# A change to a kernel

A Trainium2 kernel in Tile. Each change is traced through the code before it is run; then its result is given, and at the end why.

## The inputs

From the reference program:

~~~python
D_MODEL = 1024
BATCH = 1
SEQ = 256
DEPTH = 2
N_META = 16
BLOCK = 128
N_PAD = BLOCK - N_META
FOX_HEADS = 8
FOX_HEAD_DIM = D_MODEL // 16
FOX_WIDTH = FOX_HEADS * FOX_HEAD_DIM
GLA_HEADS = 4
GLA_WIDTH = D_MODEL // 2
GLA_DV = GLA_WIDTH // GLA_HEADS
GLA_DK = GLA_DV // 2
GLA_KWIDTH = GLA_HEADS * GLA_DK
GLA_GATE_RANK = 16
GLA_GATE_TEMP = 16.0
D_FF = ((8 * D_MODEL // 3 + 127) // 128) * 128
RMS_EPS = 1e-6
SPLIT_SIZES = (FOX_WIDTH, FOX_WIDTH, FOX_WIDTH, FOX_HEADS, GLA_KWIDTH, GLA_KWIDTH, GLA_WIDTH, GLA_GATE_RANK, GLA_WIDTH, D_MODEL, D_MODEL)
N_IN = 3 * FOX_WIDTH + FOX_HEADS + 2 * GLA_KWIDTH + 2 * GLA_WIDTH + GLA_GATE_RANK + 2 * D_MODEL
N_A_LAYERS = DEPTH // 2
N_B_LAYERS = DEPTH - N_A_LAYERS
MEM_TOKENS = 256
D_FF_2 = 2816
HEAD_DIM = 64
MEM_HEADS = 4
MEM_WIDTH = MEM_HEADS * HEAD_DIM
MLSTM_HEADS = 4
MLSTM_HEAD_DIM = 192
MLSTM_WIDTH = MLSTM_HEADS * MLSTM_HEAD_DIM
MLSTM_CHUNK = 128
CONV_WIDTH = 4
HEADS_PER_GROUP = 4
NUM_BUCKETS = 32
def setup_inputs(seed=0):
    out = dict(first_inputs(seed))
    for name, value in second_inputs(seed + 1).items():
        if name != "x":
            out[name + "_2"] = value
    return out
def setup_inputs(seed=0):
    import zlib
    import numpy as np
    out = dict(_drawn_inputs(seed))
    spreads = {}
    factors = {'g_gla_out': 2.799,
     'g_pre_ffn2': 3.656,
     'g_post_ffn2': 5.236,
     'ffn1_norm_2': 8.0,
     'ffn2_norm_2': 8.0,
     'mix_norm_2': 7.617,
     'mem_norm_2': 8.0,
     'mem_q_norm_2': 8.0,
     'mem_k_norm_2': 8.0,
     'a_h_norm_2': 41.966,
     'b_q_norm_2': 42.457,
     'kv_norm_2': 33.094,
     'kv_k_norm_2': 37.492,
     'rel_bias_2': 50.829}
    for name, (base, spread) in spreads.items():
        noise = np.random.default_rng([zlib.crc32(name.encode()), seed]).standard_normal(out[name].shape)
        drawn = base * np.exp(spread * noise) if base else spread * noise
        out[name] = __import__('jax').numpy.asarray(drawn.astype(out[name].dtype))
    for name, factor in factors.items():
        out[name] = (out[name] * factor).astype(out[name].dtype)
    return out
~~~

## The kernel

This version passes the check below. Parts that the changes do not touch are left out, as marked.

~~~python
import math
from contextlib import ExitStack
import numpy as np
import concourse.bass as bass
import concourse.tile as tile
from concourse import mybir
F32 = mybir.dt.float32
I32 = mybir.dt.int32
F32R = mybir.dt.float32r
AF = mybir.ActivationFunctionType
ALU = mybir.AluOpType
AX = mybir.AxisListType
D = 1024
KT = D // 128
SEQ = 256
META = 16
TM = META + SEQ
DFF = 2816
KF = DFF // 128
EPS = 1e-6
NEG = -1e30
LEVELS = (64, 32, 16, 8, 4, 2, 1)
DIL = ((128, 1), (512, 4), (2048, 16))
NB = 32
MAXD = 2048
HK = 383
CST = {"ident": (0, 128), "cmask": (128, 272), "tmask": (400, 128), "b64": (528, 2), "s192": (530, 24), "col": (554, 4)}
NCST = 558
GAINS = [(n, 2 * KT) for n in ("g_pre_ffn1", "g_post_ffn1", "g_pre_mix", "g_post_mix", "g_pre_ffn2", "g_post_ffn2")]
GAINS += [("g_gla_out", 8), ("b_alpha", 4), ("a_h_norm_2", 6), ("kv_norm_2", KT)]
GAINS += [(n, 2 * KT) for n in ("ffn1_norm_2", "ffn2_norm_2", "mix_norm_2", "mem_norm_2")] + [("a_conv_2", 48)]
HALF = [("mem_q_norm_2", 2), ("mem_k_norm_2", 2), ("b_q_norm_2", 1), ("kv_k_norm_2", 1)]
GCOL, NGAIN = {}, 0
# ... lines 34 to 38 left out
def laid_out(inputs):
    f = lambda a: np.ascontiguousarray(a)
    out = {n: f(inputs[n]) for n in INS}
    out["xT"] = f(np.concatenate([inputs["meta_tokens"], inputs["x"][0]]).T)
    out["memT"] = f(np.asarray(inputs["mem_2"])[0].T)
    cols = [np.reshape(inputs[n], (-1, 128)).T for n, _ in GAINS]
    cols += [np.tile(np.reshape(inputs[n], (-1, 64)).T, (2, 1)) for n, _ in HALF]
    out["gains"] = f(np.concatenate(cols, axis=1))
    return out
def t5_bucket(dist):
    e = NB // 2
    d_f = np.maximum(dist, 1).astype(np.float32)
    large = e + (np.log(d_f / np.float32(e)) / np.float32(math.log(MAXD / e)) * np.float32(NB - e)).astype(np.int32)
    large = np.minimum(large, NB - 1)
    return np.where(dist < e, dist, large)
# ... lines 54 to 84 left out
class Norm:
    def __init__(self, kern, T, gain=None, tag="x", ahead=0):
        self.kern, self.T, self.gain, self.tag, self.ahead = kern, T, gain, tag, ahead
        self.x, self.sum, self.n, self.rb, self.later, self.last = [None] * KT, None, 0, None, [], []
    def pair(self, k):
        return self.kern.pair(self.tag, self.T)
    def add(self, k, h):
        self.scaled(k, h)
        self.add_square(h)
    def scaled(self, k, h):
        kern, nc = self.kern, self.kern.nc
        g = kern.gain(self.gain, k)
        hi, lo = self.x[k] = self.pair(k)
        nc.scalar.activation(out=hi, in_=h, func=AF.Copy, scale=g)
        nc.vector.scalar_tensor_tensor(out=lo, in0=h, scalar=g, in1=hi.bitcast(F32), op0=ALU.mult, op1=ALU.subtract)
    def add_square(self, h):
        kern, nc = self.kern, self.kern.nc
        q = kern.square(h, self.T)
        self.n += 1
        if self.n > KT - self.ahead:
            self.last.append(q)
        elif self.n == 1:
            self.sum = q
        else:
            nc.vector.tensor_add(out=self.sum, in0=self.sum, in1=q)
    def raw(self):
# ... lines 111 to 113 left out
        bl = kern.blocks(self.T)
        p = kern.ps("pd")
        for j, t in enumerate((self.sum, *self.last)):
            for i, b in enumerate(bl):
                o = 96 if j and b == 144 else 0
                kern.mm(p[o:128, i:i + 1], t[:, b + o:b + 128], kern.col[:, 0:1], j == 0 and i == 0, j == len(self.last))
        r = kern.rstd_of(p[:, 0:len(bl)], len(bl))
        p = kern.ps("pd")[:, 0:self.T]
        kern.rows_to_bc(r, self.T, p)
        return p
    def r(self):
        if self.rb is None:
            p = self.raw()
            self.rb = self.kern.t("rb", [128, TM], 2)[:, 0:self.T]
            self.kern.nc.scalar.copy(out=self.rb, in_=p)
        return self.rb
PSUM = {"ps": 2, "pa": 2, "pb": 2, "pd": 2}
PAIRS = {"x": 8, "hid": 22, "r": 2}
SINGLES = {"h": 20, "t": 6, "u": 6, "uq": 2}
ROOM = {"av": (2048, 3), "ag": (2048, 3), "al": (2048, 2), "ak": (2048, 2), "fs": (1664, 2), "ft": (1536, 2),
        "fm": (2048, 1), "big": (8192, 2)}
class Kern:
    def __init__(self, ctx, tc, a, out, upto=99):
        self.tc, self.nc, self.a, self.out, self.upto = tc, tc.nc, a, out, upto
        pool = lambda name, bufs=1, **kw: ctx.enter_context(tc.tile_pool(name=name, bufs=bufs, **kw))
        self.wp = pool("wp", 2)
        self.hp = pool("hp", 4)
        self.cp = pool("cp")
        self.sp = pool("sp")
        self.tp = pool("tp", 2)
        self.pp = pool("pp", space=bass.MemoryType.PSUM)
        self.dp = pool("dp", 1, space=bass.MemoryType.DRAM)
        self.n = 0
        self.fill, self.block = False, 1
    def nm(self, s):
        self.n += 1
        return f"{s}_{self.n}"
    def ps(self, tag):
        return self.pp.tile([128, 512], F32, tag=tag, bufs=PSUM[tag], name=self.nm(tag))
    def pair(self, tag, T, dtype=F32R):
        t = self.sp.tile([128, 2, TM], dtype, tag=tag, bufs=PAIRS[tag], name=self.nm(tag))
        return t[:, 0, 0:T], t[:, 1, 0:T]
    def wide(self, tag, *shape):
        t = self.sp.tile([128, 2 * TM], F32, tag=tag, bufs=PAIRS[tag], name=self.nm(tag))
        return self.cut(t, shape)
    def s(self, tag, T=TM, p=128):
        return self.sp.tile([128, TM], F32, tag=tag, bufs=SINGLES[tag], name=self.nm(tag))[0:p, 0:T]
    def room(self, tag, *shape):
        size, bufs = ROOM[tag]
        return self.cut(self.sp.tile([128, size // 4], F32, tag=tag, bufs=bufs, name=self.nm(tag)), shape)
    def cut(self, t, shape):
        t = t[0:shape[0], 0:math.prod(shape[1:])]
        if len(shape) > 2:
            ax = "abc"[:len(shape) - 1]
            t = t.rearrange(f"p ({' '.join(ax)}) -> p {' '.join(ax)}", **dict(zip(ax, shape[1:])))
        return t
    def t(self, tag, shape, bufs=2, dtype=F32):
        return self.tp.tile(list(shape), dtype, tag=tag, bufs=bufs, name=self.nm(tag))
    def c(self, tag, shape, dtype=F32):
        return self.cp.tile(list(shape), dtype, tag=tag, name=tag)
    def wtile(self):
        return self.wp.tile([128, 2048], F32, tag="w", name=self.nm("w"))
    def load(self, w, k0, kn, c0, cw, dst=None):
        if dst is None:
            dst = self.wtile()[:, 0:kn * cw].rearrange("p (k c) -> p k c", k=kn)
        self.nc.sync.dma_start(out=dst, in_=w[k0 * 128:(k0 + kn) * 128, c0:c0 + cw].rearrange("(k p) c -> p k c", p=128))
        return dst
    def split_w(self, w, big=False, eng=None):
        k = w.shape[1]
        if big:
            t = self.room("big", 128, 2, KT, 128)[:, :, 0:k].bitcast(F32R)
            hi, lo = t[:, 0], t[:, 1]
        else:
            hi, lo = (self.hp.tile([128, KT, 128], F32R, tag=t, name=self.nm(t))[:, 0:k, :] for t in ("wh", "wl"))
        self.nc.scalar.copy(out=hi, in_=w)
        (eng or self.nc.vector).tensor_sub(out=lo, in0=w, in1=hi.bitcast(F32))
        return hi, lo
    def split(self, x, tag, flip=False):
        hi, lo = self.pair(tag, x.shape[1])
        v = u = lambda t: t
        if flip:
            u = lambda t: t.rearrange("p (b t) -> p b t", b=2)
            v = lambda t: u(t)[:, :, ::-1]
        self.nc.scalar.copy(out=v(hi), in_=u(x))
        self.nc.vector.tensor_sub(out=v(lo), in0=u(x), in1=v(hi.bitcast(F32)))
        return hi, lo
    def mm(self, ps, lhsT, rhs, start, stop):
        self.nc.tensor.matmul(ps, lhsT, rhs, start=start, stop=stop, skip_group_check=True)
    def rows(self, x):
        hi, lo = (t[0:x.shape[0]] for t in self.pair("r", x.shape[1]))
        self.nc.scalar.copy(out=hi, in_=x)
        self.nc.vector.tensor_sub(out=lo, in0=x, in1=hi.bitcast(F32))
        return hi, lo
    def row(self, n, i, m=128):
        return self.one[0:n, i:i + 1].to_broadcast([n, m])
    def spread(self, ps, sel, rows, cut, start, stop):
        hi, lo = rows
        self.mm(ps, sel, hi[:, cut], start, False)
        self.mm(ps, sel, lo[:, cut], False, stop)
    def mm3(self, ps, w, k, x, start, stop):
        (wh, wl), (xh, xl) = w, x
        self.mm(ps, wh[:, k, :], xh, start, False)
        self.mm(ps, wh[:, k, :], xl, False, False)
        self.mm(ps, wl[:, k, :], xh, False, stop)
    def tr(self, ps, x):
        p = x.shape[0]
        self.nc.tensor.transpose(ps, x, self.ident[0:p, 0:p])
    def linear(self, w, c0, nm, x, T, evac, first=False, big=True, tags=(), order=None):
        K = len(x)
        step = 2048 // (K * 128)
        wt = [None]
        def get(m):
            if m % step == 0:
                wt[0] = self.load(w, 0, K, c0 + m * 128, min(step, nm - m) * 128)
            return wt[0][:, :, m % step * 128:(m % step + 1) * 128]
        self.tiles(range(nm), get, x, T, evac, first, big, tags, order)
    def tiles(self, todo, get, x, T, evac, first=False, big=True, tags=(), order=None):
        K, n = len(x), 0
        if first:
            n = min(4, len(todo))
            ws = [self.split_w(get(m), big and i > 1, self.nc.gpsimd if i > 1 and self.block == 1 else None) for i, m in enumerate(todo[:n])]
            order = order or range(K)
            pss = [self.ps((("ps", "pa") if first is True else first)[i // 2])[:, 0:T] for i in range(n)]
            for k in order:
                for i in range(n):
                    self.mm3(pss[i], ws[i], k, x[k], k == order[0], k == order[-1])
            for i in range(n):
                evac(todo[i], pss[i])
        for i, m in enumerate(todo[n:]):
            with self.tc.high_priority(offset=200 if self.fill else 0):
                w = self.split_w(get(m), eng=self.nc.gpsimd if first and i < 2 else None)
            p = self.ps((tags + ("ps",) * len(todo))[i])[:, 0:T]
            for k in range(K):
                self.mm3(p, w, k, x[k], k == 0, k == K - 1)
            with self.tc.high_priority(offset=200 if self.fill else 0):
                evac(m, p)
    def small(self, parts, x, T):
        ws = self.wtile()[:, 0:KT * 128].rearrange("p (k c) -> p k c", k=KT)
        self.nc.gpsimd.memset(ws, 0.0)
        for c, ap in parts:
            n = ap.shape[1]
            self.nc.sync.dma_start(out=ws[:, :, c:c + n], in_=ap.rearrange("(k p) c -> p k c", p=128))
        w = self.split_w(ws)
        p = self.ps("ps")[:, 0:T]
        for k in range(KT):
            self.mm3(p, w, k, x[k], k == 0, k == KT - 1)
        return p
    def blocks(self, T):
        return [0, 128] if T == 256 else [0, 128, 144]
    def rsqrt(self, v, n):
        nc = self.nc
        t = lambda: self.t("rq", [128, 32], 6)[:, 0:n]
        stt = lambda o, i0, c, i1, op0: nc.vector.scalar_tensor_tensor(out=o, in0=i0, scalar=c, in1=i1, op0=op0, op1=ALU.mult)
        i = self.t("ri", [128, 32], 2, I32)[:, 0:n]
        nc.vector.tensor_scalar(out=i, in0=v.bitcast(I32), scalar1=-0.5, scalar2=float(0x5F1FFFF9), op0=ALU.mult, op1=ALU.add)
# ... lines 269 to 280 left out
    def rstd_of(self, p, n):
        v = self.t("rv", [128, 32], 2)[:, 0:n]
        self.nc.vector.tensor_scalar_add(v, p, EPS)
        return self.rsqrt(v, n)
    def rows_to_bc(self, r, T, ps):
        for i, b in enumerate(self.blocks(T)):
            o = 96 if b == 144 else 0
            self.nc.tensor.transpose(ps[:, b + o:b + 128], r[o:128, i:i + 1].to_broadcast([128 - o, 128]), self.ident[o:128, o:128])
    def square(self, x, T):
        q = self.s("t", T)
        self.nc.scalar.activation(out=q, in_=x, func=AF.Square)
        return q
    def gain(self, name, k):
        o = GCOL[name] + k
        return self.gains[:, o:o + 1]
    def times(self, y, ps, r, scale=None):
        r = r()
        if scale is None:
            self.nc.vector.tensor_mul(out=y, in0=ps, in1=r)
        else:
            self.nc.vector.scalar_tensor_tensor(out=y, in0=ps, scalar=scale, in1=r, op0=ALU.mult, op1=ALU.mult)
        return y
    def gate_up(self):
        return self.wtile().rearrange("p (k j c) -> p k j c", k=KT, j=2)
    def ffn(self, n, wg, wu, wd, T, evac, big=True, then=None, start=None):
        nc = self.nc
        x, r = n.x, n.r
        hid = [None] * KF
        pair = {}
        def done(i, p):
            m = i // 2
            pair[i % 2] = p
            if i % 2:
                g = self.times(self.s("t", T), pair[0], r)
                nc.scalar.activation(out=g, in_=g, func=AF.Silu)
                u = self.times(self.s("t", T), p, r)
                nc.vector.tensor_mul(out=u, in0=u, in1=g)
                hid[m] = self.split(u, "hid")
        wt = [None]
        def get(i):
            if i % 2 == 0:
                c0 = i // 2 * 128
                if start and i == 0:
                    wt[0] = start
                else:
                    wt[0] = self.gate_up()
                    self.load(wg, 0, KT, c0, 128, wt[0][:, :, 0, :])
                    self.load(wu, 0, KT, c0, 128, wt[0][:, :, 1, :])
            return wt[0][:, :, i % 2, :]
        self.tiles(range(2 * KF), get, x, T, done, start is None, big, ("pb", "pb"))
        for q in range(4):
            pss = [self.ps("ps")[:, 0:T] for _ in range(2)]
# ... lines 333 to 338 left out
            for m in range(2):
                evac(q * 2 + m, pss[m])
            if then and q < 2:
                then(q)
    def post(self, h, T, gname, half, gain):
        nc = self.nc
        ys, ny = [None] * KT, Norm(self, T, ahead=1)
        def evac(m, p):
            ny.add_square(p)
            ys[m] = self.s("h", T)
            nc.scalar.activation(out=ys[m], in_=p, func=AF.Copy, scale=self.gain(gname, m))
        def finish():
            r = ny.raw()
            new, n = [], Norm(self, T, gain)
            for k in range(KT):
                y = ys[k]
                if half:
                    nc.vector.scalar_tensor_tensor(out=y, in0=y, scalar=0.5, in1=r, op0=ALU.mult, op1=ALU.mult)
                else:
                    nc.vector.tensor_mul(out=y, in0=y, in1=r)
                nc.vector.tensor_add(out=y, in0=y, in1=h[k])
# ... lines 360 to 363 left out
        return evac, finish
    def resid(self, h, T, scale, gain):
        new, n = [None] * KT, Norm(self, T, gain)
        def evac(m, p):
            y = self.s("h", T)
            if scale == 1.0:
                self.nc.vector.tensor_add(out=y, in0=p, in1=h[m])
            else:
                self.nc.vector.scalar_tensor_tensor(out=y, in0=p, scalar=scale, in1=h[m], op0=ALU.mult, op1=ALU.add)
            new[m] = y
            if gain:
                n.add(m, y)
        return evac, new, n
# ... lines 377 to 400 left out
    def setup_late(self):
# ... lines 402 to 412 left out
        nc.vector.tensor_scalar_mul(self.bq, self.gain("b_q_norm_2", 0), 0.125)
    def to_tokens(self, xT, blocks, tag="av"):
        outs = []
        for b, n in blocks:
            p = self.ps("pb")
            w = len(xT) * 128
            for f, x in enumerate(xT):
                self.tr(p[0:n, f * 128:(f + 1) * 128], x[:, b:b + n])
            o = self.room(tag, 128, w)
            self.nc.vector.tensor_copy(out=o[0:n], in_=p[0:n, 0:w])
            outs.append(o[0:n])
        return outs
    def log_sig(self, *ze):
        nc = self.nc
        for z, e in ze:
            nc.vector.scalar_tensor_tensor(out=e, in0=z, scalar=-1.0, in1=z, op0=ALU.mult, op1=ALU.min)
            nc.scalar.activation(out=e, in_=e, func=AF.Exp)
        for z, e in ze:
            nc.scalar.activation(out=e, in_=e, func=AF.Ln, bias=1.0)
            nc.vector.scalar_tensor_tensor(out=e, in0=z, scalar=0.0, in1=e, op0=ALU.min, op1=ALU.subtract)
# ... lines 433 to 436 left out
            p = self.ps("pa")[0:META, 0:64].rearrange("q (h k) -> q h k", h=4)
# ... lines 438 to 450 left out
        p = self.ps("pb")
# ... lines 452 to 456 left out
    def fox(self, q, k, v, ncum, full):
        nc = self.nc
        vm, v0, v1 = self.to_tokens(v, ((0, META), (META, 128), (META + 128, 128)))
        T = TM if full else SEQ
# ... lines 461 to 471 left out
                p = self.ps("pa")
# ... lines 473 to 490 left out
                pt = self.ps("pb")
# ... lines 492 to 498 left out
                pm = self.ps("pb")[0:META, 0:128]
# ... lines 500 to 502 left out
            po = self.ps("pb")
# ... lines 504 to 528 left out
    def gla(self, q, k, la, full):
        nc = self.nc
        xo = META if full else 0
        two = lambda t: t.rearrange("p f x -> p (f x)")
# ... lines 533 to 548 left out
            p = self.ps("pd").rearrange("p (b f t) -> p b f t", b=2, f=2)
# ... lines 550 to 556 left out
                p = self.ps("pd")[0:META, 0:32].rearrange("p (f t) -> p f t", f=2)
# ... lines 558 to 560 left out
        E = AF.Exp
# ... lines 562 to 572 left out
            p = self.ps("pd")[0:META].rearrange("p (f t) -> p f t", f=2)
# ... lines 574 to 586 left out
            p = self.ps("pd")[:, 0:256].rearrange("p (f t) -> p f t", f=2)
# ... lines 588 to 596 left out
                p = self.ps("pd")[:, 0:256].rearrange("p (b f t) -> p b f t", b=2, f=2)
# ... lines 598 to 607 left out
                    p = self.ps("pd")[0:META, 0:16].rearrange("p (f t) -> p f t", f=2)
# ... lines 609 to 612 left out
    def gla_out(self, l, att, atm, v, gr, full):
        nc = self.nc
        T = TM if full else SEQ
# ... lines 616 to 618 left out
        ms = self.ps("pd")[:, 0:4 * len(bl)].rearrange("p (h b) -> p h b", h=4)
        os_ = []
        for h in range(4):
            hc = slice(h * 128, (h + 1) * 128)
            p = self.ps("pa")[:, 0:T]
# ... lines 624 to 633 left out
            os_.append(o)
        r = self.rstd_of(ms.rearrange("p h b -> p (h b)"), 4 * len(bl))
        outs = []
        for h in range(4):
            p = self.ps("pd")[:, 0:T]
            self.rows_to_bc(r[:, h * len(bl):(h + 1) * len(bl)], T, p)
            o = os_[h]
            nc.vector.scalar_tensor_tensor(out=o, in0=o, scalar=self.gain("g_gla_out", 4 * l + h), in1=p, op0=ALU.mult, op1=ALU.mult)
            nc.vector.tensor_mul(out=o, in0=o, in1=gr[h][:, 0:T])
            outs.append(self.split(o, "hid"))
        return outs
    def mixer1(self, l, h, n, full, gain):
        nc, a = self.nc, self.a
        x, r = n.x, n.r
        w = a["w_in"][l]
        xo = 0 if full else META
        T = TM - xo
        xs, rs = [(hi[:, xo:TM], lo[:, xo:TM]) for hi, lo in x], lambda: r()[:, xo:TM]
        def take(c0, dst, all_tokens=False, scale=None, func=None, first=False, tags=()):
            xx, rr, tt = (x, r, TM) if all_tokens else (xs, rs, T)
            def evac(m, p):
                y = self.times(dst[m][:, 0:tt], p, rr, scale)
                if func is not None:
                    nc.scalar.activation(out=y, in_=y, func=func)
            self.linear(w, c0, len(dst), xx, tt, evac, first, tags=tags)
        two = lambda n: [list(t) for t in zip(*[self.pair("hid", TM, F32) for _ in range(n)])]
        one = lambda n: [self.s("h") for _ in range(n)]
        fq, fk = two(4)
        take(512, fk, True, first=True)
        take(0, fq, scale=0.125, tags=("pb", "pb"))
        p = self.small(((0, w[:, 1536:1544]), (32, w[:, 2568:2584])), x, TM)
        wal = self.s("u", 256)[32:48]
        nc.sync.dma_start(out=wal, in_=a["w_alpha_up"][l])
        ga, ff, ls = self.s("u")[32:48], self.s("u")[0:8], self.s("u")[0:8]
        nc.vector.tensor_mul(out=ff, in0=p[0:8], in1=r()[0:8])
# ... lines 669 to 671 left out
        for f in range(2):
            p = self.ps("pd")[:, 0:TM]
            self.mm(p, wal[:, f * 128:(f + 1) * 128], ga, True, True)
            z = self.s("u")
            nc.vector.tensor_scalar_add(z, p, self.gain("b_alpha", 2 * l + f))
            zs.append((z, self.s("u")))
        self.log_sig((ff, ls), *zs)
# ... lines 679 to 683 left out
        o_fox = self.fox(fq, fk, fv, self.rows(ncum), full)
        gq, gk = two(2)
        take(1544, gq, scale=0.125)
        take(1800, gk, True)
# ... lines 688 to 691 left out
        take(2584, gr, func=AF.Silu)
        ma, mb = two(8)
        take(3096, ma, func=AF.Sigmoid)
        self.fill = False
        def ev_a(m, p):
            nc.vector.tensor_mul(out=ma[m][:, 0:T], in0=p, in1=ma[m][:, 0:T])
        self.linear(a["w_fox_o"][l], 0, 8, o_fox, T, ev_a)
        o_gla = self.gla_out(l, att, atm, gv, gr, full)
        take(4120, mb, func=AF.Sigmoid)
        ys = [None] * KT
        def ev_b(m, p):
            y = mb[m][:, 0:T]
            nc.vector.tensor_mul(out=y, in0=p, in1=y)
            nc.vector.tensor_add(out=y, in0=y, in1=ma[m][:, 0:T])
            ys[m] = self.split(y, "hid")
        self.linear(a["w_gla_o"][l], 0, 8, o_gla, T, ev_b)
        h = [t[:, xo:TM] for t in h]
        evac, finish = self.post(h, T, f"g_post_mix{l}", False, gain)
        self.linear(a["w_out"][l], 0, 8, ys, T, evac)
        return finish()
    def ffn1(self, h, nrm, T, n, l, gain, start=None, then=None):
        a = self.a
        gu = a[f"w_ffn{n}_gu"][l]
        evac, finish = self.post(h, T, f"g_post_ffn{n}{l}", True, gain)
        self.ffn(nrm, gu[:, 0:DFF], gu[:, DFF:2 * DFF], a[f"w_ffn{n}_down"][l], T, evac, start=start, then=then)
        return finish()
    def ffn2(self, h, nrm, n, l, gain, big=True, mem=False):
        a = self.a
        evac, new, nn = self.resid(h, SEQ, 0.5, gain)
        self.ffn(nrm, a[f"ffn{n}_w_gate_2"][l], a[f"ffn{n}_w_up_2"][l], a[f"ffn{n}_w_down_2"][l], SEQ, evac, big, (lambda q: self.mem_norm(l, q)) if mem else None)
        return new, nn
    def pick(self, n, i):
        t = self.s("uq", 128, n).bitcast(F32R)
        self.nc.gpsimd.tensor_copy(out=t.rearrange("p (j c) -> p j c", j=2), in_=self.ident[0:n, i:i + 2].unsqueeze(2).to_broadcast([n, 2, 64]))
        return t
    def head_norm(self, xs, gains, dst, flip=0):
        nc = self.nc
        n = len(xs)
        p = self.ps("pd")[:, 0:4 * n].rearrange("p (b h) -> p b h", b=2)
        for i, x in enumerate(xs):
            sq = self.square(x, SEQ)
            for b in range(2):
                self.mm(p[:, b, 2 * i:2 * i + 2], sq[:, b * 128:(b + 1) * 128], self.b64, True, True)
        r = self.rstd_of(p.rearrange("p b h -> p (b h)"), 4 * n)
        p = self.ps("pd")[0:2 * n, 0:SEQ]
        for b in range(2):
            self.tr(p[:, b * 128:(b + 1) * 128], r[:, b * 2 * n:(b + 1) * 2 * n])
        rT = self.rows(p)
        v = lambda t: t.rearrange("p (b t) -> p b t", b=2)
        for i, x in enumerate(xs):
            p = self.ps("pd")[:, 0:SEQ]
            self.spread(p, self.pick(2 * n, 2 * i), rT, slice(0, SEQ), True, True)
            y = v(dst[i])
            nc.vector.scalar_tensor_tensor(out=y[:, :, ::-1] if i < flip else y, in0=v(x), scalar=gains[i], in1=v(p), op0=ALU.mult, op1=ALU.mult)
    def mem_norm(self, l, part):
        if part == 0:
            self.mn = Norm(self, SEQ, f"mem_norm_2{l}")
            self.mn.pair = lambda k: self.room_pair(("ag", "ag", "ag", "al", "al", "ak", "ak", "av")[k])
        for k in range(4 * part, 4 * part + 4):
            m = self.s("u", SEQ)
            self.nc.sync.dma_start(out=m, in_=self.a["memT"][k * 128:(k + 1) * 128])
            self.mn.add(k, m)
        if part == 1:
            self.mn.r()
    def room_pair(self, tag):
        t = self.room(tag, 128, 2, SEQ).bitcast(F32R)
        return t[:, 0, :], t[:, 1, :]
    def memory(self, l, n):
        nc, a = self.nc, self.a
        r = n.r
        kv = [self.s("u", SEQ) for _ in range(4)]
        self.linear(a["w_mem_kv_2"][l], 0, 4, n.x, SEQ, lambda m, p: self.times(kv[m], p, r))
        kk = self.room("av", 128, 2, SEQ)
        kk = [kk[:, i, :] for i in range(2)]
        self.head_norm(kv[0:2], [self.gain("mem_k_norm_2", l)] * 2, kk)
        v = self.room("av", 128, 2, 256)
        for b in range(2):
            p = self.ps("pd")
            for f in range(2):
                self.tr(p[:, f * 128:(f + 1) * 128], kv[2 + f][:, b * 128:(b + 1) * 128])
            nc.vector.tensor_copy(out=v[:, b, :], in_=p[:, 0:256])
        return kk, v
    def mem_attention(self, q, k, v):
        nc = self.nc
        out = []
        for f in range(2):
            tts = []
            for hh in range(2):
                rs = slice(hh * 64, hh * 64 + 64)
                p = self.ps("pa").rearrange("p (b k) -> p b k", b=2)
                for b in range(2):
                    self.mm(p[:, b, :], q[f][rs, b * 128:(b + 1) * 128], k[f][rs], True, True)
                st = self.t("fst", [128, 4], 4)
                nc.vector.tensor_reduce(out=st[:, 0:2], in_=p, axis=AX.X, op=ALU.max, negate=True)
                s = self.room("al", 128, 2, 256)
                for b in range(2):
                    nc.scalar.activation(out=s[:, b, :], in_=p[:, b, :], func=AF.Exp, bias=st[:, b:b + 1], accum_out=st[:, 2 + b:3 + b])
                rd = self.t("frd", [128, 2], 4)
                nc.vector.reciprocal(out=rd, in_=st[:, 2:4])
                pt = self.ps("pb").rearrange("p (k t) -> p k t", k=2)
                for b in range(2):
                    nc.vector.tensor_scalar_mul(s[:, b, :], s[:, b, :], rd[:, b:b + 1])
                    for kb in range(2):
                        self.tr(pt[:, kb, b * 128:(b + 1) * 128], s[:, b, kb * 128:(kb + 1) * 128])
                tt = self.room("ak", 128, 2, 256)
                nc.vector.tensor_copy(out=tt, in_=pt)
                tts.append(tt)
            po = self.ps("pb")[:, 0:SEQ]
            for hh in range(2):
                rs = slice(hh * 64, hh * 64 + 64)
                hc = slice((2 * f + hh) * 64, (2 * f + hh + 1) * 64)
                for kb in range(2):
                    self.mm(po[rs], v[:, kb, hc], tts[hh][:, kb, :], kb == 0, kb == 1)
            out.append(self.split(po, "hid"))
        return out
    def value_tokens(self, vT):
        vt = self.room("big", 128, 2, 768)
        for b in range(2):
            for f0, fn in ((0, 4), (4, 2)):
                p = self.ps("pb")
                for f in range(fn):
                    self.tr(p[:, f * 128:(f + 1) * 128], vT[f0 + f][:, b * 128:(b + 1) * 128])
                self.nc.vector.tensor_copy(out=vt[:, b, f0 * 128:(f0 + fn) * 128], in_=p[:, 0:fn * 128])
        return vt
    def mixer_a(self, h, n, mem, gain):
        nc, a = self.nc, self.a
        T = SEQ
# ... lines 819 to 823 left out
        def ev_qk(m, p):
            y = self.times(self.s("t", T), p, r)
            c = qk[m]
            g = lambda j: self.gain("a_conv_2", 12 * j + m)
            nc.scalar.activation(out=c, in_=y, func=AF.Copy, scale=g(3))
            for j in range(3):
                n = 3 - j
                nc.vector.scalar_tensor_tensor(out=c[:, n:T], in0=y[:, 0:T - n], scalar=g(j), in1=c[:, n:T], op0=ALU.mult, op1=ALU.add)
            nc.scalar.activation(out=c, in_=c, func=AF.Silu)
        vT, qm = [self.s("h", T) for _ in range(6)], [self.s("h", T) for _ in range(2)]
        ev = {"qk": (0, ev_qk), "v": (1536, lambda m, p: self.times(vT[m], p, r)), "qm": (3080, lambda m, p: self.times(qm[m], p, r))}
        def pair(name, m0, tags=()):
            c0, f = ev[name]
            self.linear(w, c0 + m0 * 128, 2, x, T, lambda m, p: f(m0 + m, p), tags=tags)
        self.linear(w, 0, 4, x, T, ev_qk, True)
        pair("v", 0, ("pb", "pb"))
        for m, (name, m0) in zip((4, 6, 8, 10), (("v", 2), ("v", 4), ("qm", 0), (None, 0))):
            pair("qk", m)
            if name:
                pair(name, m0)
        p = self.small([(32 * j, w[:, 3072 + 4 * j:3076 + 4 * j]) for j in range(2)], x, T)
        row = lambda: self.s("u", T, 4)
        zi, zf = row(), self.s("u", T)[32:36]
        nc.vector.tensor_mul(out=zi, in0=p[0:4], in1=r()[0:4])
# ... lines 848 to 861 left out
        nM = self.rows(nM)
        p = self.ps("pb")[:, 0:16].rearrange("p (j b h) -> p j b h", j=2, b=2)
        for j, t in enumerate((u, m)):
            for bb in range(2):
                self.tr(p[:, j, bb, :], t[:, bb * 128:(bb + 1) * 128])
        um = self.t("um", [128, 2, 2, 4], 1)
        nc.vector.tensor_copy(out=um, in_=p)
        em = self.t("em", [128, 2, 4], 1)
        nc.scalar.activation(out=em, in_=um[:, 1], func=AF.Exp, scale=-1.0)
        qn = self.pair("hid", T, F32)
        self.head_norm(qm, [self.mq[:, 0:1]] * 2, qn)
        v = self.value_tokens(vT)
        om = self.mem_attention(qn, *mem)
        wts = []
        den = self.ps("pd")[:, 0:8].rearrange("p (b h) -> p b h", b=2)
        pieces = {0: ((0, 128, 0), (1, 64, 0)), 1: ((1, 64, 64), (2, 128, 0)), 2: ((3, 128, 0), (4, 64, 0)), 3: ((4, 64, 64), (5, 128, 0))}
        for hd in range(4):
            p = self.ps("pa")
            sel = self.row(4, hd)
            self.spread(p[:, 0:256], sel, nM, slice(0, 256), True, True)
            self.spread(p[:, 256:384], sel, nM, slice(128, 256), True, True)
            e = self.room("fs", 128, 384)
            for cs in (slice(0, 128), slice(256, 384)):
                nc.vector.tensor_add(out=p[:, cs], in0=p[:, cs], in1=self.tmask)
            nc.scalar.activation(out=e[:, 0:256], in_=p[:, 0:256], func=AF.Exp, bias=um[:, 0, 0, hd:hd + 1])
            nc.scalar.activation(out=e[:, 256:384], in_=p[:, 256:384], func=AF.Exp, bias=um[:, 0, 1, hd:hd + 1])
            p2 = self.ps("pb")
            for ks, ts, ps in ((slice(0, 128), slice(0, 256), slice(0, 256)), (slice(128, 256), slice(128, 256), slice(256, 384))):
                for j, (ft, cn, ro) in enumerate(pieces[hd]):
# ... lines 891 to 898 left out
        dd, dn, vv = (self.t(t, [128, 8], 1) for t in ("dd", "dn", "dv"))
        flat = lambda t: t.rearrange("p b h -> p (b h)")
        nc.vector.tensor_copy(out=dn, in_=flat(den))
        nc.vector.scalar_tensor_tensor(out=dd, in0=dn, scalar=-1.0, in1=dn, op0=ALU.mult, op1=ALU.max)
# ... lines 903 to 905 left out
        num = [t for _ in range(3) for t in self.pair("hid", T, F32)]
        msq = [self.ps("pd")[:, 0:4] for _ in range(2)]
        for ft in range(6):
            p = self.ps("pa")[:, 0:T]
            for hd in range(4):
                for f2, cn, ro in pieces[hd]:
# ... lines 912 to 922 left out
        nc.vector.tensor_mul(out=dd, in0=dd, in1=self.rsqrt(vv, 8))
        p = self.ps("pd")[0:4, 0:T]
        for bb in range(2):
            self.tr(p[:, bb * 128:(bb + 1) * 128], dd[:, bb * 4:bb * 4 + 4])
        sT = self.rows(p)
        so = [self.s("h", T) for _ in range(6)]
        self.linear(w, 2304, 6, x, T, lambda m, p: self.times(so[m], p, r))
        for t in so:
            nc.scalar.activation(out=t, in_=t, func=AF.Sigmoid)
        cat = []
        for ft, (ha, hb) in enumerate(((0, 0), (0, 1), (1, 1), (2, 2), (2, 3), (3, 3))):
            p = self.ps("pd")[:, 0:T]
            self.spread(p, self.row(4, ha) if ha == hb else self.pick(4, ha), sT, slice(0, T), True, True)
            o = num[ft]
            nc.vector.scalar_tensor_tensor(out=o, in0=o, scalar=self.gain("a_h_norm_2", ft), in1=p, op0=ALU.mult, op1=ALU.mult)
            nc.vector.tensor_mul(out=o, in0=o, in1=so[ft])
            cat.append(self.split(o, "hid"))
        cat += om
        evac, new, nn = self.resid(h, T, 1.0, gain)
        self.linear(a["a_w_out_2"][0], 0, 8, cat, T, evac)
        return new, nn
    def shared_kv(self, h, r):
        n = Norm(self, SEQ, "kv_norm_2", "hid")
        for k in range(KT):
            n.scaled(k, h[k])
        kv = [self.s("h", SEQ) for _ in range(12)]
        self.linear(self.a["w_kv_2"], 0, 12, n.x, SEQ, lambda m, p: self.times(kv[m], p, r))
        k = self.room("big", 128, 6, SEQ)
        k = [k[:, i, :] for i in range(6)]
        self.head_norm(kv[0:6], [self.gain("kv_k_norm_2", 0)] * 6, k)
        return k, self.value_tokens(kv[6:12])
    def rel_bias(self):
        nc, a = self.nc, self.a
        rel = self.c("rel", [NB, 12])
        nc.sync.dma_start(out=rel, in_=a["rel_bias_2"])
        self.scr = self.dp.tile([12, HK], F32, name="scr")
        for g in range(3):
            hot, vec = self.room("ft", NB, HK), self.room("fs", 4, HK)
            nc.sync.dma_start(out=hot, in_=a["c_hot"][:, g * HK:(g + 1) * HK])
            nc.sync.dma_start(out=vec, in_=a["c_off"][:, g * HK:(g + 1) * HK])
            p = self.ps("pd")[0:4, 0:HK]
            self.mm(p, rel[:, 4 * g:4 * g + 4], hot, True, True)
            nc.vector.tensor_add(out=vec, in0=p, in1=vec)
            nc.sync.dma_start(out=self.scr[4 * g:4 * g + 4], in_=vec)
    def bias(self, h):
        b = self.room("ag", 128, 256)
        ap = self.scr[:]
        self.nc.sync.dma_start(out=b, in_=bass.AP(tensor=ap.tensor, offset=ap.offset + h * HK, ap=[[1, 128], [1, 256]]))
        return b
    def mixer_b(self, h, n, k, v, gain):
        nc, a = self.nc, self.a
        T = SEQ
        x, r = n.x, n.r
        q = [self.s("h", T) for _ in range(8)]
        st = self.t("bst", [128, 12, 2], 1)
        den = self.t("bden", [128, 12, 2], 1)
        ss = []
        cut = (slice(0, 256), slice(256, 384))
        def queries(m0, **kw):
            self.linear(a["b_w_q_2"][0], m0 * 128, 4, x, T, lambda m, p: self.times(q[m0 + m], p, r), **kw)
        def scores(qn, f0, heads):
            for hd in heads:
                rs, f = slice((hd % 2) * 64, (hd % 2) * 64 + 64), hd // 2
                p = self.ps("pa")
                self.mm(p[:, 0:256], qn[f - f0][rs, 128:256], k[f][rs, 0:256], True, True)
                self.mm(p[:, 256:384], qn[f - f0][rs, 0:128], k[f][rs, 0:128], True, True)
                s = self.wide("hid", 128, 384)
                bias = self.bias(hd)
                for j in range(2):
                    nc.vector.tensor_tensor_reduce(out=s[:, cut[j]], in0=p[:, cut[j]], in1=bias[:, j * 128:256], scale=1.0, scalar=-3e38, op0=ALU.add, op1=ALU.max, accum_out=st[:, hd, j:j + 1])
                nm = self.t("fnm", [128, 2], 4)
                nc.vector.tensor_scalar_mul(nm, st[:, hd, :], -1.0)
                for j in range(2):
                    nc.scalar.activation(out=s[:, cut[j]], in_=s[:, cut[j]], func=AF.Exp, bias=nm[:, j:j + 1], accum_out=den[:, hd, j:j + 1])
                ss.append(s)
        r()
        queries(0, first=True, big=False)
        qa = [t for _ in range(2) for t in self.pair("hid", T, F32)]
        self.head_norm(q[0:4], [self.bq] * 4, qa, 4)
        queries(4, tags=("pb", "pb"))
        qb = [t for _ in range(2) for t in self.pair("x", T, F32)]
        self.head_norm(q[4:8], [self.bq] * 2 + [self.mq[:, 1:2]] * 2, qb, 2)
        scores(qa, 0, range(8))
        scores(qb, 4, range(8, 12))
        mem = self.memory(1, self.mn)
        om = self.mem_attention(qb[2:4], *mem)
        lse = self.t("blse", [128, 12, 2], 1)
        nc.scalar.activation(out=lse, in_=den, func=AF.Ln)
        nc.vector.tensor_add(out=lse, in0=lse, in1=st)
        g3 = lambda t: t.rearrange("p (g h) b -> p g (h b)", g=3)
        top = self.t("btop", [128, 8], 1)
        nc.vector.tensor_max(out=top, in0=g3(lse)[:, 0], in1=g3(lse)[:, 1])
        nc.vector.tensor_max(out=top, in0=top, in1=g3(lse)[:, 2])
        nc.vector.tensor_sub(out=g3(lse), in0=g3(lse), in1=top.unsqueeze(1).to_broadcast([128, 3, 8]))
        nc.scalar.activation(out=lse, in_=lse, func=AF.Exp)
        nc.vector.tensor_add(out=top, in0=g3(lse)[:, 0], in1=g3(lse)[:, 1])
        nc.vector.tensor_add(out=top, in0=top, in1=g3(lse)[:, 2])
        nc.vector.reciprocal(out=top, in_=top)
        nc.vector.reciprocal(out=den, in_=den)
        nc.vector.tensor_mul(out=den, in0=den, in1=lse)
        nc.vector.tensor_mul(out=g3(den), in0=g3(den), in1=top.unsqueeze(1).to_broadcast([128, 3, 8]))
        cat = []
        for f in range(6):
            po = self.ps("pa")[:, 0:T]
            for hh in range(2):
                hd = 2 * f + hh
                rs, hc = slice(hh * 64, hh * 64 + 64), slice(hd * 64, (hd + 1) * 64)
                s = ss[hd]
                for j in range(2):
                    nc.vector.tensor_scalar_mul(s[:, cut[j]], s[:, cut[j]], den[:, hd, j:j + 1])
                pt = self.ps("pb")
                self.tr(pt[:, 0:128], s[:, 256:384])
                self.tr(pt[:, 128:256], s[:, 0:128])
                self.tr(pt[:, 256:384], s[:, 128:256])
                tt = self.room("ft", 128, 384)
                nc.vector.tensor_copy(out=tt, in_=pt[:, 0:384])
                self.mm(po[rs, 0:256], v[:, 0, hc], tt[:, 0:256], True, False)
                self.mm(po[rs, 128:256], v[:, 1, hc], tt[:, 256:384], False, True)
            cat.append(self.split(po, "hid", True))
        cat += om
        evac, new, nn = self.resid(h, T, 1.0, gain)
        self.linear(a["b_w_out_2"][0], 0, 8, cat, T, evac, ("ps", "pd"), False, order=(6, 7, 0, 1, 2, 3, 4, 5))
        return new, nn
    def store(self, h, off=0):
        for k in range(KT):
            self.nc.sync.dma_start(out=self.out[k * 128:(k + 1) * 128], in_=h[k][:, off:off + SEQ])
    def run(self):
        upto = self.upto
# ... lines 1051 to 1056 left out
        for l in range(2):
            nxt = "g_pre_ffn11" if l == 0 else "ffn1_norm_20"
            T2 = SEQ if l else TM
            for f in (lambda h, n: self.ffn1(h, n, TM, 1, l, f"g_pre_mix{l}", None if l else self.start), lambda h, n: self.mixer1(l, h, n, l == 0, f"g_pre_ffn2{l}"), lambda h, n: self.ffn1(h, n, T2, 2, l, nxt, then=(lambda q: self.mem_norm(0, q)) if l else None)):
                if step == upto:
                    return self.store(h, META if h[0].shape[1] == TM else 0)
                h, n = f(h, n)
                if step == 0:
                    self.setup_late()
                step += 1
        mem = self.memory(0, self.mn)
        if upto == 6:
            return self.store(h)
# ... lines 1070 to 1072 left out
        if upto == 7:
            return self.store(h)
        h, n = self.mixer_a(h, n, mem, "ffn2_norm_20")
        if upto == 8:
            return self.store(h)
# ... lines 1078 to 1087 left out
INS = [
    "w_in", "w_alpha_up", "b_f", "w_fox_o", "w_gla_o", "w_out", "w_ffn1_gu", "w_ffn1_down", "w_ffn2_gu", "w_ffn2_down",
    "ffn1_w_gate_2", "ffn1_w_up_2", "ffn1_w_down_2", "ffn2_w_gate_2", "ffn2_w_up_2", "ffn2_w_down_2", "w_mem_kv_2",
    "a_w_in_2", "a_gate_bias_2", "a_w_out_2", "b_w_q_2", "b_w_out_2", "w_kv_2", "rel_bias_2",
]
def build(nc, shapes, upto=99):
    args = {n: nc.dram_tensor(f"in_{n}", s, mybir.dt.from_np(d), kind="ExternalInput").ap() for n, (s, d) in shapes.items()}
    out = nc.dram_tensor("out", (D, SEQ), F32, kind="ExternalOutput").ap()
    with tile.TileContext(nc) as tc, ExitStack() as ctx:
        Kern(ctx, tc, args, out, upto).run()
def kernel(**inputs):
    import concourse.bacc as bacc
    from concourse.bass_utils import run_bass_kernel_spmd
    nc = bacc.Bacc("TRN2", target_bir_lowering=False, num_devices=1)
    arrays = laid_out(inputs)
    arrays.update(shape_constants())
    build(nc, {n: (v.shape, v.dtype) for n, v in arrays.items()})
    r = run_bass_kernel_spmd(nc, [{f"in_{n}": v for n, v in arrays.items()}], core_ids=[0])
    return np.ascontiguousarray(r.results[0]["out"].T)[None]
~~~

## The check

Each version is built for the chip and then run in the instruction-level simulator with its race detector on. The run must end, and the outputs must be finite and agree with the reference within bounds. A version can fail by a data race, a semaphore race, a deadlock, NaN or inf, wrong values, a read of memory that it has not written, or a refusal by the build. The simulator fills memory that was never written with NaN and refuses most reads of bytes that still belong to an earlier tile. Tile gives a tile its slot at its first write; tiles of one tag take their slots in the order in which the code first writes them, while other ready work may be reordered; a deadlock over slots is found when the kernel is built.

## Change 1, to the kernel above

~~~diff
--- before.py
+++ after.py
@@ -219,14 +219,18 @@
         p = x.shape[0]
         self.nc.tensor.transpose(ps, x, self.ident[0:p, 0:p])
     def linear(self, w, c0, nm, x, T, evac, first=False, big=True, tags=(), order=None):
-        K = len(x)
+        self.tiles(range(nm), self.columns(w, c0, nm, len(x)), x, T, evac, first, big, tags, order)
+    def columns(self, w, c0, nm, K):
         step = 2048 // (K * 128)
         wt = [None]
         def get(m):
             if m % step == 0:
                 wt[0] = self.load(w, 0, K, c0 + m * 128, min(step, nm - m) * 128)
             return wt[0][:, :, m % step * 128:(m % step + 1) * 128]
-        self.tiles(range(nm), get, x, T, evac, first, big, tags, order)
+        return get
+    def single(self, w, c0, nm, x, T, evac):
+        get = self.columns(w, c0, nm, len(x))
+        return lambda m, tag: self.tiles([m], get, x, T, evac, tags=(tag,))
     def tiles(self, todo, get, x, T, evac, first=False, big=True, tags=(), order=None):
         K, n = len(x), 0
         if first:
@@ -757,20 +761,26 @@
         t = self.room(tag, 128, 2, SEQ).bitcast(F32R)
         return t[:, 0, :], t[:, 1, :]
     def memory(self, l, n):
+        tile, rest = self.memory_parts(l, n)
+        for m in range(4):
+            tile(m, "ps")
+        return rest()
+    def memory_parts(self, l, n):
         nc, a = self.nc, self.a
         r = n.r
         kv = [self.s("u", SEQ) for _ in range(4)]
-        self.linear(a["w_mem_kv_2"][l], 0, 4, n.x, SEQ, lambda m, p: self.times(kv[m], p, r))
-        kk = self.room("av", 128, 2, SEQ)
-        kk = [kk[:, i, :] for i in range(2)]
-        self.head_norm(kv[0:2], [self.gain("mem_k_norm_2", l)] * 2, kk)
-        v = self.room("av", 128, 2, 256)
-        for b in range(2):
-            p = self.ps("pd")
-            for f in range(2):
-                self.tr(p[:, f * 128:(f + 1) * 128], kv[2 + f][:, b * 128:(b + 1) * 128])
-            nc.vector.tensor_copy(out=v[:, b, :], in_=p[:, 0:256])
-        return kk, v
+        def rest():
+            kk = self.room("av", 128, 2, SEQ)
+            kk = [kk[:, i, :] for i in range(2)]
+            self.head_norm(kv[0:2], [self.gain("mem_k_norm_2", l)] * 2, kk)
+            v = self.room("av", 128, 2, 256)
+            for b in range(2):
+                p = self.ps("pd")
+                for f in range(2):
+                    self.tr(p[:, f * 128:(f + 1) * 128], kv[2 + f][:, b * 128:(b + 1) * 128])
+                nc.vector.tensor_copy(out=v[:, b, :], in_=p[:, 0:256])
+            return kk, v
+        return self.single(a["w_mem_kv_2"][l], 0, 4, n.x, SEQ, lambda m, p: self.times(kv[m], p, r)), rest
     def mem_attention(self, q, k, v):
         nc = self.nc
         out = []
@@ -978,8 +988,6 @@
         den = self.t("bden", [128, 12, 2], 1)
         ss = []
         cut = (slice(0, 256), slice(256, 384))
-        def queries(m0, **kw):
-            self.linear(a["b_w_q_2"][0], m0 * 128, 4, x, T, lambda m, p: self.times(q[m0 + m], p, r), **kw)
         def scores(qn, f0, heads):
             for hd in heads:
                 rs, f = slice((hd % 2) * 64, (hd % 2) * 64 + 64), hd // 2
@@ -995,16 +1003,24 @@
                 for j in range(2):
                     nc.scalar.activation(out=s[:, cut[j]], in_=s[:, cut[j]], func=AF.Exp, bias=nm[:, j:j + 1], accum_out=den[:, hd, j:j + 1])
                 ss.append(s)
+        w, ev = a["b_w_q_2"][0], lambda m, p: self.times(q[m], p, r)
         r()
-        queries(0, first=True, big=False)
+        self.linear(w, 0, 4, x, T, ev, True, False)
         qa = [t for _ in range(2) for t in self.pair("hid", T, F32)]
         self.head_norm(q[0:4], [self.bq] * 4, qa, 4)
-        queries(4, tags=("pb", "pb"))
+        query = self.single(w, 512, 4, x, T, lambda m, p: ev(4 + m, p))
+        query(0, "pb")
+        query(1, "pb")
+        for i in range(2):
+            scores(qa, 0, (2 * i, 2 * i + 1))
+            query(2 + i, "pa")
         qb = [t for _ in range(2) for t in self.pair("x", T, F32)]
         self.head_norm(q[4:8], [self.bq] * 2 + [self.mq[:, 1:2]] * 2, qb, 2)
-        scores(qa, 0, range(8))
-        scores(qb, 4, range(8, 12))
-        mem = self.memory(1, self.mn)
+        tile, rest = self.memory_parts(1, self.mn)
+        for i in range(4):
+            scores(qa if i < 2 else qb, 0 if i < 2 else 4, (4 + 2 * i, 5 + 2 * i))
+            tile(i, "pa")
+        mem = rest()
         om = self.mem_attention(qb[2:4], *mem)
         lse = self.t("blse", [128, 12, 2], 1)
         nc.scalar.activation(out=lse, in_=den, func=AF.Ln)
~~~

### Trace

1. The diff, hunk by hunk.
- Hunk 1: `linear` is split into `columns` (the `get` closure, weight tag "w", 2 slots) and `tiles`; new `single` runs one column tile per call with a chosen PSUM tag.
- Hunk 2: `memory` becomes `memory_parts`, which returns the per-tile call and `rest`; it touches "u" (6 slots), "av" (3), "pd", and the PSUM tag passed in.
- Hunk 3: the `queries` helper is removed.
- Hunk 4: `mixer_b` interleaves `scores` with `query` and `tile`; it touches "pa", "pb", "x" (8), "hid" (22), "ag" (3), "w", "wh"/"wl" (4 each), "t", "h".

2. `linear`, `columns`, `single`. K = 8 gives step = 2048 // 1024 = 2. `get(0)` and `get(2)` load 256 columns; `get(1)` and `get(3)` read the second half of `wt[0]`. Every caller of `single` goes m = 0, 1, 2, 3, so each load precedes its use. In `tiles([m], ...)`, `first` is False, n = 0, the tag is `(tags + ("ps",) * 1)[0]`, and `split_w` gets `eng=None`, so VectorE subtracts, as it did for these calls before. `memory(0, ...)` with `tile(m, "ps")` emits the old sequence unchanged.

3. Query indices. The first call covers columns 0 to 511 into `q[0..3]` with first=True, big=False. `single(w, 512, 4, ...)` covers 512 + 128m into `q[4 + m]`, equal to the old `m0 * 128`. All four are emitted before `head_norm(q[4:8], ...)`.

4. Head order. The first loop gives heads (0,1), (2,3). The second gives i=0: (4,5), i=1: (6,7) with `qa`, f0=0, f = 2, 3; i=2: (8,9), i=3: (10,11) with `qb`, f0=4, `qn[0]`, `qn[1]`. `ss.append(s)` still runs 0 to 11, so `ss[hd]` is the right head.

5. "pa", 2 slots. The sequence is score 0, score 1, query 2, score 2, score 3, query 3, then score, score, tile four times. Each tile is opened by a matmul with start=True and released by a VectorE reader emitted directly after it (`tensor_tensor_reduce` or `times`). Each allocation waits only on readers emitted earlier. Whether those readers can themselves be blocked is the question of steps 6 to 8.

6. "x", "hid", "w".
- `qb` takes two "x" tiles while the eight `n.x` pairs fill the tag. Its first write, in `head_norm`, is emitted after `query(3, "pa")`, the last reader of `x`, so the slots come free.
- "hid": 2 tiles of `qa` plus 12 `s` tiles as before; the first four are taken earlier, while `x` is live under another tag. The peak does not rise.
- "w": the tile loaded at `query(2)` is last read by the split in `query(3)`; the one at `tile(0)` by `tile(1)`. One is held at a time across `scores`, which uses none.
- `kv` takes four "u" tiles, written in order 0 to 3; `scores` uses no "u".
None of these closes a cycle.

7. "ag", 3 slots. `scores` calls `bias = self.bias(hd)`, which does `b = self.room("ag", 128, 256)` and fills it by DMA. `mem_norm` sets `self.mn.pair = lambda k: self.room_pair(("ag", "ag", "ag", "al", "al", "ak", "ak", "av")[k])`, so `mn.x[0..2]` occupy all three "ag" slots from their write until their last reader. The readers are the `mm3` calls of the memory projection, each looping `for k in range(K)` over all of `x`. Are these tiles written before or after the bias tiles? The call of `ffn2(..., mem=True)` for layer 1 lies in the omitted part of `run`. The printed lines fix this much: `mixer_b` uses `self.mn` for layer 1 without calling `mem_norm`, `mem_norm` is printed only as the `then` hook of `ffn`, and `Norm.scaled` writes the pairs at once. For the passing version to use gain `mem_norm_21`, the three "ag" tiles are first written before `mixer_b` begins, so before every bias tile in tag order.

8. How did the passing version cope? It emitted all 12 `scores` before `memory(1, self.mn)`. Bias 0 needed an "ag" slot that frees only after the fourth memory tile's matmuls. That passes only because the scheduler may run ready work early: the memory projection used "ps", "w", "wh"/"wl" and "u". Its "ps" predecessors were the query tiles 6 and 7, which do not depend on `scores`, and `scores` used only "pa". The projection ran ahead, released "ag", and the biases followed. The old order was thus safe through the separation of "ps" from "pa".

9. The new order, traced.
- Bias 0's DMA needs an "ag" slot.
- All three are held until the `mm3` loop of `tile(3, "pa")` has read `mn.x[0..2]`.
- `tile(0..3)` now write "pa" tiles, and tiles of one tag are first written in code order. Score 0 and score 1 take both "pa" slots first.
- Score 0's "pa" tile is released by `tensor_tensor_reduce(out=s..., in0=p..., in1=bias...)`, which needs bias 0. Score 1 likewise needs bias 1.
- `query(2, "pa")` is next in the tag and gets no slot, and neither does any later "pa" tile, `tile(3)` included.
The cycle is: bias 0 waits for "ag", "ag" waits for `tile(3)`, `tile(3)` waits for "pa", "pa" waits for bias 0. No reordering breaks it, since `tile(3)` is the 18th "pa" tile of the sequence and both slots are pinned by the first two. The remark in step 5 that each wait points backwards is true for "pa" alone; the "ag" wait points forwards.

10. Remaining places. `rest()` takes two "av" tiles beside `mn.x[7]`, three in all, as before. `mn.r()` was computed in `mem_norm` part 1 and "rb" has 2 slots: `mn.rb` and `n.rb`, unchanged. No pool grows, PSUM stays at 8 banks, and every operand type matches the earlier calls.

11. Weighing. The arithmetic, indices and accumulation flags are unchanged. The one fault is the slot cycle between "ag" and "pa", which holds on every schedule and is met when the kernel is built, before any simulation. The residual doubt is the omitted part of `run`, where the layer-1 `mem_norm` call sits, but the printed use of `self.mn` places it before `mixer_b`. The forecast is a deadlock over slots found by the build.

Verdict before the run: it deadlocks (chance of passing: 6 in 100).

### Result

The version deadlocked.

~~~text
DeadlockException: Deadlock detected!
Tile ag_3928_24830 (needed by I-24831, InstDMACopy from kernel.py::980) is waiting for a slot of tag 'ag' of pool 'sp' (bufs=3); all of that tag's slots are held by ag_3759_23913, ag_3762_23920, ag_3765_23928.
Tile uq_3970_24991 (needed by I-24992, InstTensorCopy from kernel.py::729) is waiting for a slot of tag 'uq' of pool 'sp' (bufs=2); all of that tag's slots are held by uq_3966_24979, uq_3968_24985.
Tile pa_3937_24856 (needed by I-24857, InstMatmult from kernel.py::201) is waiting for a slot of tag 'pa' of pool 'pp' (bufs=2); all of that tag's slots are held by pa_3926_24826, pa_3930_24838.
Tile wh_4009_25142 (needed by I-25144, InstTensorCopy from kernel.py::188) is waiting for a slot of tag 'wh' of pool 'hp' (bufs=4); all of that tag's slots are held by wh_3935_24852, wh_3946_24906, wh_3986_25032, wh_3997_25086.
Tile w_4114_25540 (needed by I-25541, InstDMACopy from kernel.py::179) is waiting for a slot of tag 'w' of pool 'wp' (bufs=2); all of that tag's slots are held by w_4008_25140, w_4109_25530.
If the tiles on a line above must be live at the same time, raise bufs= for their tag or give some of them another tag.
  line 1120, in kernel: build(nc, {n: (v.shape, v.dtype) for n, v in arrays.items()})
  line 1112, in build: with tile.TileContext(nc) as tc, ExitStack() as ctx:
~~~

## Trying a fix

Steps 7 and 9 found it: ag_3928 is a bias tile behind the three "ag" pairs of `mn.x`; pa_3937 is `query(2, "pa")`, behind scores pa_3926 and pa_3930. The bias needs slots outside the projection; "fs" holds 1664 bytes against 1024 and is otherwise unused in `mixer_b`.

~~~diff
--- before.py
+++ after.py
@@ -976,5 +976,5 @@
             nc.sync.dma_start(out=self.scr[4 * g:4 * g + 4], in_=vec)
     def bias(self, h):
-        b = self.room("ag", 128, 256)
+        b = self.room("fs", 128, 256)
         ap = self.scr[:]
         self.nc.sync.dma_start(out=b, in_=bass.AP(tensor=ap.tensor, offset=ap.offset + h * HK, ap=[[1, 128], [1, 256]]))
~~~

Bias 0 no longer waits for `tile(3, "pa")`, so scores 0 and 1 can release "pa" and every later tile follows in order. Each bias ends at its two reduces, so two "fs" slots suffice, and no pool grows. "hid" still peaks at 2 + 12 + 2 + 6 = 22. The remaining risk is an "fs" tile of an omitted line held into `mixer_b`, or a second slot cycle; both look unlikely. Chance of passing: 90 in 100.

The patched version passed the check.

The run confirms that moving the bias to "fs" clears the build and the simulator's check; the patched version was not run on a chip. It cures the fault and adds no order, keeping the whole interleaving; biases now have 2 slots, not 3. The guess that no left-out "fs" tile blocks them held. "“hid” still peaks at 2 + 12 + 2 + 6 = 22" is false: 22 is the total that `mixer_b` writes, and `qa` is released before `cat` begins.

## Why change 1 failed

The check's rule that tiles of one tag are first written in code order decides the case: no memory tile on "pa" can pass a score that waits for its bias. The same `bias` line stood in the passing kernel. There the memory projection used "ps", which `scores` never takes, so it could run ahead and release "ag".

On a chip. The build stops while the instructions are being ordered, so no program exists and nothing reaches a chip.

The trace in hindsight. The forecast was right. Steps 7 and 9 decided it, and the count in step 9 holds: 6 "pa" tiles in the first loop and 12 in the second make `tile(3)` the 18th. Step 5 deferred the blocking question, and step 9 answered it. Step 7 rested on the left-out `run` for where the layer-1 `mem_norm` is called, and said so; the message bears it out, since the three "ag" holders carry lower numbers than the waiting bias tile. Step 6's "hid" argument rested partly on left-out code; the message names no "hid" wait, and the patched version passed with that tag unchanged.

To carry over. When a change interleaves two stages or moves one onto another PSUM tag, list for each tag which long-lived tiles fill its slots and where their last reader is emitted. A tile that waits on a later-emitted reader deadlocks once that reader queues in a tag behind the waiting tile's consumer and that tag has too few slots to reach it.
